# A change to a kernel

A Trainium2 kernel in raw Bass. Each change is traced through the code before it is run; then its result is given, and at the end why.

## The inputs

From the reference program:

~~~python
D_MODEL = 1024
BATCH = 1
SEQ = 512
DEPTH = 2
N_MIXERS = 2
EPS = 1e-6
POOL_WINDOWS = (2, 4, 8, 16)
N_POOL_GROUPS = len(POOL_WINDOWS)
POOL_GROUP_DIM = D_MODEL // N_POOL_GROUPS
HEAD_DIM = 64
N_HEADS = D_MODEL // HEAD_DIM
D_ATTN = N_HEADS * HEAD_DIM
ATTN_PATTERNS = ((128, 1), (512, 4), (2048, 16))
N_ATTN_GROUPS = len(ATTN_PATTERNS)
HEAD_GROUPS = tuple(N_HEADS // N_ATTN_GROUPS + (1 if g < N_HEADS % N_ATTN_GROUPS else 0) for g in range(N_ATTN_GROUPS))
ROPE_THETA = 10000.0
D_FF = -(-8 * D_MODEL // (3 * 256)) * 256
N_POOL_LAYERS = (DEPTH + 1) // 2
N_ATTN_LAYERS = DEPTH // 2
NEG_INF = -1e30
MIX_WIDTH = D_MODEL
SGU_CHUNK = 128
SGU_WIDTH = MIX_WIDTH // 2
SGU_GROUPS = 4
SGU_GROUP_DIM = SGU_WIDTH // SGU_GROUPS
ATT_WIDTH = MIX_WIDTH - SGU_WIDTH
ATT_HEAD_DIM = 64
ATT_HEADS = ATT_WIDTH // ATT_HEAD_DIM
IDX_HEADS = 4
IDX_HEAD_DIM = 64
TOPK_MAX = 256
ROPE_THETA_2 = 500000.0
ROPE_FRACTION = 4
D_FF_2 = 2816
Q_BLOCK = 128
RMS_EPS = 1e-6
def setup_inputs(seed=0):
    out = dict(first_inputs(seed))
    for name, value in second_inputs(seed + 1).items():
        if name != "x":
            out[name + "_2"] = value
    return out
def setup_inputs(seed=0):
    import zlib
    import numpy as np
    out = dict(_drawn_inputs(seed))
    spreads = {}
    factors = {'ada_b_2': 3.999,
     'norm_ffn1_2': 8.0,
     'norm_mix_2': 6.584,
     'sgu_b_2': 8.0,
     'norm_ffn2_2': 8.0,
     'final_norm_2': 2.73}
    for name, (base, spread) in spreads.items():
        noise = np.random.default_rng([zlib.crc32(name.encode()), seed]).standard_normal(out[name].shape)
        drawn = base * np.exp(spread * noise) if base else spread * noise
        out[name] = __import__('jax').numpy.asarray(drawn.astype(out[name].dtype))
    for name, factor in factors.items():
        out[name] = (out[name] * factor).astype(out[name].dtype)
    return out
~~~

## The kernel

This version passes the check below. Parts that the changes do not touch are left out, as marked.

~~~python
from contextlib import ExitStack
import numpy as np
import concourse.bass as bass
from concourse import mybir
P = 128
S = 512
D = 1024
KC = D // P
NB = S // P
DFF = 2816
NF = DFF // P
HD = 64
# ... lines 13 to 15 left out
SLAB = 1024
# ... lines 17 to 21 left out
FR = mybir.dt.float32r
# ... lines 23 to 91 left out
def program(nc, x, norm_mix, norm_ffn, norm_final, pool_w_in, pool_w_group, pool_scale, pool_w_out,
# ... lines 93 to 95 left out
    with ExitStack() as ctx:
# ... lines 97 to 152 left out
        w_hi_more = place("w_hi_more", [P, 2, SLAB], FR, at=ada_at)
        w_lo_more = place("w_lo_more", [P, 2, SLAB], FR, at=ada_at + 2 * SLAB * 4)
# ... lines 155 to 210 left out
        bank = [ctx.enter_context(nc.psum_tensor(f"bank{i}", [P, S], F32)) for i in range(8)]
# ... lines 212 to 221 left out
        s_used = sem("slab_used_by_pe")
# ... lines 223 to 295 left out
        s_sumT = sem("head_sums_turned")
        s_sumA = sem("head_sums_in_token_order")
        s_sumB = sem("head_sums_back")
        s_even = sem("even_chunk_of_a_slab_done")
        s_part = sem("first_part_added_to_x")
        s_ratio = sem("second_mean_over_first_variance")
        s_first = sem("first_half_of_x_turned")
        s_second = sem("second_half_of_x_turned")
        s_gain = sem("final_gain_loaded")
        s_wgt = sem("first_half_of_x_gained")
        s_ssq = sem("token_sum_of_squares_by_act")
        s_ynat2 = sem("y_first_half_scaled_by_act")
        s_t = sem("weight_block_sum_ready")
        s_evac = sem("product_copied_by_act")
        s_comb = sem("products_added")
        s_sil = sem("gate_activated")
        s_mul = sem("gate_times_up_ready")
        s_ssum = sem("h_block_sum_ready")
        s_shi = sem("h_block_sum_hi_ready")
        s_slo = sem("h_block_sum_lo_ready")
        def kview(w):
            return w.rearrange("(k p) c -> p k c", p=P)
        def pairs_of(w, col0, n_pairs):
            v = kview(w)
            return [v[:, 4 * half:4 * half + 4, col0 + 256 * j:col0 + 256 * j + 256]
                    for j in range(n_pairs) for half in range(2)]
        def down_slabs(w):
            v = kview(w)
            return [v[:, 2 * kk:2 * kk + 2, 512 * half:512 * half + 512] for half in range(2) for kk in range(NF // 2)]
        ROTATED = ("q", "k", "iq", "ik")
        A1_GROUPS = [(2, [(kind, 2 * j), (kind, 2 * j + 1)]) for kind in ("q", "k", "v") for j in range(4)]
        A2_GROUPS = [(2, [("iq", 0), ("iq", 1)]), (1, [("ik", 0)])]
        for kind in ("q", "k", "va", "u", "v"):
            A2_GROUPS += [(2, [(kind, 2 * j), (kind, 2 * j + 1)]) for j in range(2)]
        wg = pool_w_group[0].rearrange("g (k p) e -> p (g k) e", p=P)
        n_slabs, n_loads = 0, 0
        N0, R0 = {}, {}
        for name, n in [("pool_in", 8), ("group", 2), ("pool_out", 8), ("ffn0", 66), ("proj0", 24), ("out0", 8),
                        ("ffn1", 66), ("ffn2", 66), ("proj1", 23), ("out1", 8), ("ffn3", 66), ("ffn4", 66),
                        ("proj2", 23), ("out2", 8), ("ffn5", 66)]:
            N0[name], R0[name] = n_slabs, n_loads
            n_slabs += n + (30 if name in [f"ffn{f}" for f in BLOCKED] else 0)
            n_loads += n
        def load_of(n):
            return n - 30 * sum(n >= N0[f"ffn{f}"] + 74 for f in BLOCKED)
        def slab_of(r):
            return r + 30 * sum(r >= R0[f"ffn{f}"] + 44 for f in BLOCKED)
        def raw_slab(n):
            return raw[:, load_of(n) % RAW, :]
        PRODUCT_LOAD = {0: 0, 3: 2, 5: 3}
        PRODUCT_SUM = {1: 1, 2: 2, 4: 3, 6: 4}
# ... lines 347 to 356 stand in the diff
        up_of = [ffn_w_up[0], ffn_w_up[1]] + [None] * 4
        down_of = [ffn_w_down[0], ffn_w_down[1], ffn1_w_out_2[0], ffn2_w_out_2[0], ffn1_w_out_2[1], ffn2_w_out_2[1]]
        for f, w in ((2, ffn1_w_in_2[0]), (3, ffn2_w_in_2[0]), (4, ffn1_w_in_2[1]), (5, ffn2_w_in_2[1])):
            gate_of[f], up_of[f] = w[:, 0:DFF], w[:, DFF:2 * DFF]
        H0 = {name: 8 * i for i, name in enumerate(
            ["n0", "n1", "n2", "attn0", "n3", "n5", "n6", "attn1", "n7", "n8", "n9", "attn2", "n10"])}
        KEPT = [{2: "n5", 3: "n7", 4: "n8", 5: "n10"}[f] for f in BLOCKED]
        HT0 = {name: 8 * i for i, name in enumerate(["n5", "n6", "n7", "n8", "n9", "n10"])}
        SCALED_AFTER = {0: "n0", 1: "n1", 2: "n2", 3: "n3"}
        GAIN_ROW = {0: VEC_ROWS["norm_mix"], 1: VEC_ROWS["norm_ffn"], 2: VEC_ROWS["norm_mix"] + KC, 3: VEC_ROWS["norm_ffn"] + KC}
        X_BANKS = (2, 3, 4, 6)
        def nth(q):
            return q + 1 if q < 4 else q
        def sq_count(q, k):
            return 24 + 2 * k + q - 3 if q in (4, 5) else 8 * (q - 1) + k + 1
        def sum_count(q, k):
            return 7 * (q - 1) + k if q < 4 else (21 + 2 * (k - 1) + q - 3 if q < 6 else 6 * q - 3 + k)
        OT0 = [0, 8, 12]
        SPREAD_BANKS = (6, 7, 4, 5)
        ON0 = [0, 9, 17]
        OUT_BANK = {"pool_out": 4, "out0": 0, "out1": 0, "out2": 0}
        STEP_BANKS = (0, 1, 6, 7)
        MIX_BANKS = (0, 1, 6)
        TILE_U = 15
        SGU_AT = {20: (0, 1), 22: (2, 3)}
        ROUNDS = {12: 1, 13: 1, 14: 2, 15: 3, 16: 3, 17: 2, 18: 2, 19: 2}
        LAST_ROUNDS = {20: 1, 21: 5, 22: 2}
        MIX_ROUNDS = range(0, 8)
        assert sum(ROUNDS.values()) == TOPK // 8 == sum(LAST_ROUNDS.values()) + len(MIX_ROUNDS)
        V0 = [0, 8, 12]
        ACT0 = {"pool": 0} | {f: 8 + NF * f for f in range(6)}
        A0 = []
        for pair_at in range(0, HEAD_GROUPS[0][1], 2):
            for h in (pair_at, pair_at + 1):
                A0.append((h, 0, [(4 * h, 0, 0, 0, P, 0), (4 * h + 1, P, 0, P, 2 * P, P)]))
            for h in (pair_at, pair_at + 1):
                A0.append((h, 3, [(4 * h + 2, 2 * P, P, 0, 2 * P, P), (4 * h + 3, 3 * P, 2 * P, 2 * P, 2 * P, P)]))
        for g in (1, 2):
            for h in range(*HEAD_GROUPS[g]):
                A0.append((h, 0, [(4 * h + r, r * P, r * P, r * P, P, (2 + g) * P) for r in range(4)]))
        LAST_STEP = {h: s for s, (h, _, _) in enumerate(A0)}
        DONE_AT = {s: h for h, s in LAST_STEP.items()}
        V_EARLY = 6
        V_STEP = {12: 6, 15: 7}
        DILATED = HEAD_GROUPS[0][1]
        O_VECTOR = (6, 8, 10, 12)
        ATT = [dict(nh=16, u0=0, h0=0, nu=len(A0), b=a1), dict(nh=8, u0=len(A0), h0=16 - len(O_VECTOR), p0=16, nu=32, b=a2),
               dict(nh=8, u0=len(A0) + 32, h0=24 - len(O_VECTOR), p0=48, nu=32, b=a2)]
        def o_count(h, by_vector):
            return sum((g in O_VECTOR) == by_vector for g in range(h + 1))
# ... lines 407 to 418 left out
        for name in N0:
# ... lines 420 to 422 left out
            elif name.startswith("ffn") and int(name[3:]) not in BLOCKED:
# ... lines 424 to 427 left out
        FILL, at = {}, 2
# ... lines 429 to 448 left out
        def _(sp):
            def load(r, src, i=0, shape=None, wait=True):
                if r >= RAW and wait:
                    last = r - RAW
                    f = next((f for f in BLOCKED if 4 <= last - R0[f"ffn{f}"] < 44), None)
                    if f is None:
                        sp.wait_ge(s_lo, slab_of(last) + 1 + 4 * i)
                    else:
                        blocks_free(f, (last - R0[f"ffn{f}"]) % 4, (last - R0[f"ffn{f}"]) // 4 - 1)
                dst = raw[:, r % RAW, :].rearrange("p (k c) -> p k c", c=shape)
                return sp.dma_start(dst, src).then_inc(s_load[r % RAW], 16)
            def blocks_free(f, x, b):
                if x in (0, 3):
                    sp.wait_ge(s_lo, N0[f"ffn{f}"] + 4 + (1 if x == 0 else 6) + 7 * b)
# ... lines 463 to 471 left out
            def load_ffn(f):
                nb = R0[f"ffn{f}"]
# ... lines 474 to 537 left out
        def _(pool):
# ... lines 539 to 550 left out
            def mix_tables(m):
                pool.wait_ge(s_used, N0[f"proj{m}"])
# ... lines 553 to 566 left out
            def positions(m):
                pool.wait_ge(s_adastep, 8 * N_MOD * (m + 2))
                if 2 * m in BLOCKED:
                    pool.wait_ge(s_used, N0[f"ffn{2 * m}"] + 74)
                pool.dma_start(side["ang"][:, 3, :].bitcast(I32), positions_2[0:1, :].to_broadcast([P, S])).then_inc(s_pos, 16)
            def project_lo(m):
                nb = N0[f"proj{m}"]
# ... lines 574 to 603 left out
        def _(act):
# ... lines 605 to 609 left out
            def split_hi(nb, i=0):
                if nb >= n_slabs:
                    return
                r = load_of(nb)
                act.wait_ge(s_load[r % RAW], 16 * (r // RAW + 1) + 16 * i)
                for m in (1, 2):
                    if nb == N0[f"proj{m}"] + 2:
                        act.wait_ge(s_ik2, 32 * m)
                if nb >= SPL:
                    act.wait_ge(s_used, nb - SPL + 1 + 4 * i)
                nc.scalar.activation(w_hi[:, nb % SPL, :], raw_slab(nb), ACT.Copy).then_inc(s_hi, 1)
# ... lines 621 to 655 left out
            def silu_table():
                nc.scalar.activation(scratch1[:], small[:, 65:66], ACT.Silu)
            def norm_tail(q, hname, shift):
                if q == 5:
                    act.wait_ge(s_ratio, 1)
                    nc.scalar.activation(sd4[:, 0, :], sd4[:, 3, :], ACT.Sqrt, bias=small[:, 65:66])
                    nc.scalar.activation(sd4[:, 2, :], sd4[:, 1, :], ACT.Sqrt).then_inc(s_sd, 1)
                else:
                    act.wait_ge(s_mean, nth(q) - 1)
                    nc.scalar.activation(sd4[:, 0, :], bank[7][:, 0:NB], ACT.Sqrt, bias=small[:, 65:66]).then_inc(s_sd, 1)
                if shift is not None and shift % 72 != 24:
                    silu_table()
                base = H0[hname]
                for k in range(KC):
                    act.wait_ge(s_htmp, HT0[hname] + k + 1)
                    src = h_f[:, k, :] if hname in KEPT else work[:, k % 4, :]
                    if shift is None:
                        nc.scalar.activation(h_hi[:, k, :], src, ACT.Copy).then_inc(s_hhi, 1)
                    else:
                        if k == 0:
                            act.wait_ge(s_mod, 18 if shift < 72 else 36)
                        nc.scalar.activation(h_hi[:, k, :], src, ACT.Identity,
                                             bias=mod[:, shift + k:shift + k + 1]).then_inc(s_hhi, 1)
            def residual_squares(q, ks):
                for k in ks:
                    square_chunk(q, k)
                    if q == 4:
                        square_chunk(5, k)
                    if q in SCALED_AFTER:
                        gained_hi(q, k)
            def act_his(f, kk):
                m = N0[f"ffn{f}"] + 4 + 63
                act.wait_ge(s_mul, 22 * order(f) + 2 * kk + 2)
                if kk < 3:
                    act.wait_ge(s_lo, m + (1, 4, 6)[kk] + 1)
                else:
                    for c in (2 * kk, 2 * kk + 1):
                        act.wait_ge(s_used, m + (1, 2, 4, 5)[(c - 6) // 4] + 1)
                for c in (2 * kk, 2 * kk + 1):
                    nc.scalar.activation(act_hi[:, c, :], act_f[:, c, :], ACT.Copy).then_inc(s_ahi, 1)
            def blocked_ffn(f):
                n, r, o = N0[f"ffn{f}"], R0[f"ffn{f}"], order(f)
                shift = {2: 0, 3: 48, 4: 72, 5: 120}[f]
                l, which = shift // 72, shift % 72 // 48
                def product_hi(p, j, i):
                    m = n + 4 + 7 * p + j
                    if j in PRODUCT_LOAD:
                        x = r + 4 + 4 * p + PRODUCT_LOAD[j]
                        act.wait_ge(s_load[x % RAW], 16 * (x // RAW + 1) + 32 * i)
                        src = raw[:, x % RAW, :]
# ... lines 706 to 713 stand in the diff
                def sum_hi(x):
                    act.wait_ge(s_ssum, 4 * o + x + 1)
                    if x > 1:
                        nc.scalar.activation(s_tile[:, x, 0], sum_f[:, x], ACT.Copy).then_inc(s_shi, 1)
                        return
                    for k in range(4):
                        add = shift_sums[:, l, which, k:k + 1] if x == 0 else mod[:, shift + 4 + k:shift + 5 + k]
                        nc.scalar.activation(s_tile[:, x, 0, k, :], sum_f[:, x, k, :], ACT.Identity, bias=add).then_inc(s_shi, 1)
                def body(p, i, last=False):
                    m, e, muls = n + 4 + 7 * p, 30 * o + 3 * p, 22 * o + 2 * (p + 1)
                    one = bank[(1 + p) % 2]
                    act.wait_ge(s_used, m + 1 + 14 * i)
                    act.wait_ge(s_mul, muls - 1 + 4 * i)
                    nc.scalar.activation(work[:, 0, :], one[:], ACT.Copy).then_inc(s_evac, 1)
                    product_hi(p, 3, i)
                    if last:
                        act_his(f, 0)
                    act.wait_ge(s_used, m + 2 + 14 * i)
                    act.wait_ge(s_mul, muls + 4 * i)
                    nc.scalar.activation(work[:, 1, :], bank[2][:], ACT.Copy).then_inc(s_evac, 1)
                    product_hi(p, 4, i)
                    act.wait_ge(s_used, m + 3 + 14 * i)
                    nc.scalar.activation(work[:, 2, :], one[:], ACT.Copy).then_inc(s_evac, 1)
                    product_hi(p, 5, i)
                    product_hi(p, 6, i)
                    act.wait_ge(s_comb, e + 1 + 6 * i)
                    nc.scalar.activation(work[:, 0, :], work[:, 0, :], ACT.Silu).then_inc(s_sil, 1)
                    if last:
                        act_his(f, 1)
                        split_hi(n + 74)
                        act_his(f, 2)
                        split_hi(n + 75)
                    else:
                        product_hi(p + 1, 0, i)
                        product_hi(p + 1, 1, i)
                    act.wait_ge(s_used, m + 7 + 14 * i)
                    nc.scalar.activation(work[:, 3, :], one[:], ACT.Silu).then_inc(s_sil, 1)
# ... lines 751 to 767 stand in the diff
                body(0, 4)
                body(1, 4, True)
            def ffn(f, q_next):
                nb, at, dt, aa = N0[f"ffn{f}"], AT0[f"ffn{f}"], DT0[f"ffn{f}"], ACT0[f]
                def body(i, first=False):
                    split_hi(nb + 2, i)
                    split_hi(nb + 3, i)
                    if first:
                        deviation(2 * f + 1)
                    for c in range(2):
                        if f < 2:
                            act.wait_ge(s_gate, NF * f + c + 1 + 2 * i)
                            nc.scalar.activation(work[:, c, :], work[:, c, :], ACT.Silu).then_inc(s_actT, 1)
                        else:
                            act.wait_ge(s_used, nb + 2 + 4 * i)
                            nc.scalar.activation(work[:, c, :], bank[c][:], ACT.Silu).then_inc(s_actT, 1)
                    split_hi(nb + 4, i)
                    split_hi(nb + 5, i)
                    for c in range(2):
                        act.wait_ge(s_dveT, dt + c + 1 + 2 * i)
                        nc.scalar.activation(act_hi[:, bass.ds(i * 2 + c, 1), :], work[:, 2 + c:3 + c, :], ACT.Copy).then_inc(s_ahi, 1)
                if f in BLOCKED:
                    blocked_ffn(f)
                    nb += 30
                else:
                    if f < 2:
                        body(0, True)
                    with act.Fori(1 if f < 2 else 0, NF // 2) as i:
                        body(i)
                for s in range(22):
                    if f in BLOCKED and s + 3 < NF // 2:
                        act_his(f, s + 3)
                    if s < 21:
                        split_hi(nb + 44 + s + 2)
                    if f in (2, 4) and s in (17, 19):
                        j = (s - 17) // 2
                        act.wait_ge(s_tab, f - 2 + j + 1)
                        nc.scalar.activation(side["cos"][:, j, :], side["cos"][:, j, :], ACT.Sin).then_inc(s_sin, 1)
                    if 12 <= s < 16 and q_next is not None:
                        residual_squares(q_next, (s - 12,))
                if q_next is None:
                    return
                if q_next not in SCALED_AFTER:
                    root_table()
                residual_squares(q_next, (4, 5, 6))
                split_hi(nb + 67)
                residual_squares(q_next, (7,))
            def out_phase(name, q_next):
                nb = N0[name]
                for j in range(4):
                    split_hi(nb + 2 * j + 2)
                    split_hi(nb + 2 * j + 3)
                    residual_squares(q_next, (2 * j, 2 * j + 1))
            def out_rest(name, q_next):
                nb = N0[name]
                root_table()
                split_hi(nb + 5)
                for j in range(4):
                    if j < 3:
                        split_hi(nb + 6 + j)
                    residual_squares(q_next, (2 * j,))
                    if j == 3:
                        split_hi(nb + 9)
                    residual_squares(q_next, (2 * j + 1,))
            def project(m, groups, bufs):
                nb, at = N0[f"proj{m}"], AT0[f"proj{m}"]
# ... lines 834 to 843 left out
                for g, (slabs, tiles) in enumerate(groups + [(0, [])]):
# ... lines 845 to 848 left out
                    for j in range(slabs):
# ... lines 850 to 852 left out
                        if slot < 23:
                            split_hi(n + 2 + j)
# ... lines 855 to 867 left out
                    if m == 0 and tiles and tiles[0][0] == "v":
                        for _, idx in tiles:
                            act.wait_ge(s_used, n)
# ... lines 871 to 907 left out
                    for kind, idx in tiles:
                        if m == 0 and kind == "v":
                            continue
                        act.wait_ge(s_used, n)
# ... lines 912 to 926 left out
            def mix(m):
                t = ATT[m]
                u0, b_, nu, nh = t["u0"], a2, t["nu"], t["nh"]
                out = N0[f"out{m}"]
# ... lines 931 to 955 left out
                for u in range(nu):
# ... lines 957 to 966 left out
                    if u == 0:
                        split_hi(out + 1)
                    if u in OUT_SPLIT:
                        split_hi(out + OUT_SPLIT[u])
# ... lines 971 to 978 left out
            def dilated_attention():
# ... lines 980 to 1006 left out
                for s in range(n_steps):
                    if s in V_STEP:
                        split_v(V_STEP[s])
                    if s == 9:
                        split_hi(N0["out0"] + 1)
# ... lines 1012 to 1046 left out
            nb = N0["pool_in"]
            split_hi(nb)
            act.wait_ge(s_setup, 1)
            link(nc.scalar.activation(vec[:], bank[5][:, 0:N_VEC], ACT.Copy))
            for k in range(KC):
                gained_hi(0, k)
                if k == 1:
                    split_hi(nb + 1)
# ... lines 1055 to 1058 left out
            split_hi(nb + 2)
            link(nc.scalar.activation(adab[:], bank[5][:, P:P + 2 * N_MOD * KC], ACT.Copy))
            split_hi(nb + 3)
            nc.scalar.activation(cact[:], vec[:, VEC_ROWS["c"]:VEC_ROWS["c"] + KC], ACT.Silu).then_inc(s_vec, 1)
            for j in range(4):
                if j < 3:
                    split_hi(nb + 4 + 2 * j)
# ... lines 1066 to 1068 left out
                if j < 3:
                    split_hi(nb + 5 + 2 * j)
            nb = N0["group"]
            for j in range(2):
                split_hi(nb + j + 2)
                for c in range(4 - 4 * j, 8 - 4 * j):
                    act.wait_ge(s_used, nb + j + 1)
# ... lines 1076 to 1078 left out
            ffn(0, 2)
# ... lines 1080 to 1082 left out
            ffn(1, 4)
# ... lines 1084 to 1086 left out
            for l in range(2):
                q = 5 + 3 * l
                ffn(2 + 2 * l, q + 1)
# ... lines 1090 to 1094 left out
                ffn(3 + 2 * l, q + 3 if l == 0 else None)
# ... lines 1096 to 1117 left out
        def _(dve):
# ... lines 1119 to 1130 left out
            def add_square(q, k):
# ... lines 1132 to 1140 left out
                V.tensor_tensor(total, total, part, ALU.add).then_inc(s_sum, 1)
                if q == 4:
                    add_square(5, k)
            def rstd_columns(q):
                inv = sd4[:, 1, :]
                if q == 5:
                    first = sd4[:, 3, :]
                    dve.wait_ge(s_mean, nth(q) - 1)
                    link(V.tensor_scalar(first, bank[7][:, 0:NB], EPS, None, ALU.add))
# ... lines 1150 to 1164 left out
            def norm_tail(q, hname, gains, shift=None):
# ... lines 1166 to 1171 left out
                for k in range(KC + 1):
# ... lines 1173 to 1177 left out
                    if k:
# ... lines 1179 to 1181 left out
                        V.scalar_tensor_tensor(out=h_lo[:, c, :], in0=normed(c), scalar=sh,
                                               in1=h_hi[:, c, :].bitcast(F32), op0=ALU.add, op1=ALU.subtract)\
                            .then_inc(s_hlo, 1)
            def residual(c, src, gate):
                V.scalar_tensor_tensor(out=xT[:, c, :], in0=src, scalar=1.0 if gate is None else gate[:, c:c + 1],
                                       in1=xT[:, c, :], op0=ALU.mult, op1=ALU.add).then_inc(s_x, 1)
            def act_los(f, kk):
                for c in (2 * kk, 2 * kk + 1):
                    dve.wait_ge(s_ahi, ACT0[f] + c + 1)
                    V.tensor_tensor(act_lo[:, c, :], act_f[:, c, :], act_hi[:, c, :].bitcast(F32), ALU.subtract).then_inc(s_alo, 1)
            def blocked_ffn(f):
                n, r, o = N0[f"ffn{f}"], R0[f"ffn{f}"], order(f)
                shift = {2: 0, 3: 48, 4: 72, 5: 120}[f]
                l, which = shift // 72, shift % 72 // 48
                def loaded(p, x, i):
                    a = r + 4 + 4 * p + x
                    dve.wait_ge(s_load[a % RAW], 16 * (a // RAW + 1) + 32 * i)
                    return raw[:, a % RAW, :]
                def weight_sum(p, j, i):
                    t = 40 * o + 4 * p + 8 * i
                    if j == 1:
                        low, up = loaded(p, 0, i), loaded(p, 1, i)
                        ins = V.tensor_tensor(t_sum[1][:], up, low, ALU.subtract)
                    elif j == 2:
                        up = loaded(p, 3, i)
                        dve.wait_ge(s_t, t + 1)
                        ins = V.tensor_tensor(t_sum[2][:], up, t_sum[1][:], ALU.subtract)
                    elif j == 4:
                        up, low = loaded(p, 3, i), loaded(p, 1, i)
                        ins = V.tensor_tensor(t_sum[4][:], up, low, ALU.subtract)
                    else:
                        up = loaded(p, 2, i)
                        dve.wait_ge(s_t, t + 2)
                        ins = V.tensor_tensor(t_sum[6][:], up, t_sum[2][:], ALU.subtract)
                    ins.then_inc(s_t, 1)
                def product_lo(p, j, i):
                    dve.wait_ge(s_hi, n + 4 + 7 * p + j + 1 + 14 * i)
                    src = raw[:, (r + 4 + 4 * p + PRODUCT_LOAD[j]) % RAW, :] if j in PRODUCT_LOAD else t_sum[j][:]
                    hi, lo = product_slab(f, j)
                    V.tensor_tensor(lo, src, hi.bitcast(F32), ALU.subtract).then_inc(s_lo, 1)
                def sum_lo(x):
                    if x > 1:
                        dve.wait_ge(s_shi, 10 * o + 8 + x - 1)
                        V.tensor_tensor(s_tile[:, x, 1], sum_f[:, x], s_tile[:, x, 0].bitcast(F32), ALU.subtract).then_inc(s_slo, 1)
                        return
                    for k in range(4):
                        dve.wait_ge(s_shi, 10 * o + 4 * x + k + 1)
                        add = shift_sums[:, l, which, k:k + 1] if x == 0 else mod[:, shift + 4 + k:shift + 5 + k]
                        V.scalar_tensor_tensor(out=s_tile[:, x, 1, k, :], in0=sum_f[:, x, k, :], scalar=add,
                                               in1=s_tile[:, x, 0, k, :].bitcast(F32), op0=ALU.add, op1=ALU.subtract).then_inc(s_slo, 1)
                def body(p, i, last=False):
# ... lines 1233 to 1239 stand in the diff
                    def times(at, other, half):
                        dve.wait_ge(s_sil, sil + half + 1 + 4 * i)
                        dve.wait_ge(s_comb, e + 3 + 6 * i)
                        V.tensor_tensor(act_f[:, bass.ds(i * 4 + 2 * b, 2), 256 * half:256 * half + 256],
                                        work[:, at, :].rearrange("p (c s) -> p c s", c=2),
                                        work[:, other, :].rearrange("p (c s) -> p c s", c=2), ALU.mult).then_inc(s_mul, 1)
                    product_lo(p, 3, i)
                    weight_sum(p, 6, i)
                    product_lo(p, 4, i)
# ... lines 1249 to 1264 stand in the diff
                        split_lo(n + 75)
                    else:
                        product_lo(p + 1, 1, i)
                        weight_sum(p + 1, 2, i)
                        product_lo(p + 1, 2, i)
                        weight_sum(p + 1, 4, i)
                    times(3, 1, 1)
                def block(k0, q0):
                    return h_f[:, k0:k0 + 4, q0:q0 + 256]
                split_lo(n + 2)
                V.tensor_tensor(sum_f[:, 0], block(0, 256), block(4, 256), ALU.add).then_inc(s_ssum, 1)
# ... lines 1276 to 1298 stand in the diff
                body(0, 4)
                body(1, 4, True)
            def ffn(f, q_next, gate):
                nb, at, dt, aa = N0[f"ffn{f}"], AT0[f"ffn{f}"], DT0[f"ffn{f}"], ACT0[f]
                late = 1 if f < 2 else 0
                done = N_MOD * f - late
                def ada_half(i, half):
                    dve.wait_ge(s_adaload[half], 16 * (done + 1) + 16 * i)
                    for j in range(4):
                        k = 4 * half + j
                        if k:
                            dve.wait_ge(s_adastep, 8 * done + k + 8 * i)
                        w = ada_w[:, half, j, :]
                        if k == 0:
                            ins = V.tensor_scalar(ada_acc[:], w, cact[:, 0:1], None, ALU.mult)
                        else:
                            ins = V.scalar_tensor_tensor(out=ada_acc[:], in0=w, scalar=cact[:, k:k + 1], in1=ada_acc[:],
                                                         op0=ALU.mult, op1=ALU.add)
                        ins.then_inc(s_adastep, 1)
                def body(i, ada, first=False):
                    split_lo(nb + 2, i)
                    if ada:
                        ada_half(i, 0)
                    split_lo(nb + 3, i)
                    if first:
                        rstd_columns(2 * f + 1)
                        dve.wait_ge(s_spread, 2 * f + 2)
                        V.tensor_copy(rstd_all[:], bank[6][:]).then_inc(s_wide, 1)
                        dve.wait_ge(s_wide, f + 1)
                    if f < 2:
                        for c in range(2):
                            dve.wait_ge(s_used, nb + 2 + 4 * i)
                            V.tensor_tensor(work[:, c, :], bank[c][:], rstd_all[:], ALU.mult).then_inc(s_gate, 1)
                    if ada:
                        ada_half(i, 1)
                    if ada:
                        dve.wait_ge(s_adastep, 8 * done + 8 + 8 * i)
                        V.transpose(ada_turned[:].rearrange("p b r -> p (b r)"), ada_acc[:]).then_inc(s_adaturn, 1)
                        dve.wait_ge(s_adaturn, done + 1 + i)
                        V.tensor_reduce(ada_cols[:], ada_turned[:], AX_X, ALU.add).then_inc(s_adacols, 1)
                    split_lo(nb + 4, i)
                    split_lo(nb + 5, i)
                    dve.wait_ge(s_alo, aa + 2 * i)
                    if f < 2:
                        for c in range(2):
                            dve.wait_ge(s_used, nb + 4 + 4 * i)
                            V.tensor_tensor(work[:, 2 + c, :], bank[2 + c][:], rstd_all[:], ALU.mult).then_inc(s_up, 1)
                    for c in range(2):
                        dve.wait_ge(s_actT, at + c + 1 + 2 * i)
                        if f < 2:
                            dve.wait_ge(s_up, NF * f + c + 1 + 2 * i)
                            V.tensor_tensor(work[:, 2 + c, :], work[:, 2 + c, :], work[:, c, :], ALU.mult).then_inc(s_dveT, 1)
                        else:
                            dve.wait_ge(s_used, nb + 4 + 4 * i)
# ... lines 1353 to 1357 left out
                    if ada:
                        dve.wait_ge(s_adamm, done + 1 + i)
                        for r in range(4):
                            rows = slice(32 * r, 32 * r + 32)
                            ins = V.tensor_tensor(mod[rows, bass.ds(i * 4 + 4 * done, 4)],
                                                  bank[5][rows, 0:S // 32].rearrange("p (j r) -> p r j", r=4)[:, r, :],
                                                  adab[rows, bass.ds(i * 4 + 4 * done, 4)], ALU.add)
# ... lines 1365 to 1387 left out
                def down_done(half, c):
                    if c < 3:
                        dve.wait_ge(s_down, 6 * f + 3 * half + c + 1)
                    else:
                        dve.wait_ge(s_used, nb + 44 + 11 * (half + 1))
# ... lines 1393 to 1425 left out
            def modulation_gains(l):
                m = 72 * l
                dve.wait_ge(s_mod, 18 * (l + 1))
                for n, (vecname, sc) in enumerate((("f1", 8), ("mix2", 32), ("f2", 56))):
                    r = VEC_ROWS[vecname] + 8 * l
                    ins = V.scalar_tensor_tensor(out=coefs[:, l, n, :], in0=mod[:, m + sc:m + sc + 8], scalar=1.0,
                                                 in1=vec[:, r:r + 8], op0=ALU.add, op1=ALU.mult)
# ... lines 1433 to 1435 left out
                for n, s in enumerate((0, 48)):
                    V.tensor_tensor(shift_sums[:, l, n, :], mod[:, m + s:m + s + 4], mod[:, m + s + 4:m + s + 8], ALU.add)
                V.tensor_scalar(coefs[:, l, 3, :], mod[:, m + 16:m + 24], 0.5, None, ALU.mult)
                link(V.tensor_scalar(coefs[:, l, 4, :], mod[:, m + 64:m + 72], 0.5, None, ALU.mult))
            def out_phase(name, q_next, gate):
                nb, dt = N0[name], DT0[name]
                for j in range(4):
# ... lines 1443 to 1445 left out
                    for c in (2 * j, 2 * j + 1):
                        dve.wait_ge(s_used, nb + 2 * j + 2)
# ... lines 1448 to 1454 left out
            def rope_tables(m, step):
# ... lines 1456 to 1463 left out
                if step % 2:
                    magic = 1.5 * 2.0 ** 23
                    link(V.tensor_scalar(t, ang, 1.0 / (2.0 * np.pi), quarter, ALU.mult, ALU.add))
                    link(V.tensor_scalar(t, t, magic, None, ALU.add))
                    link(V.tensor_scalar(t, t, -magic, None, ALU.add))
                    return
                src = ang
                for part in two_pi_parts():
                    link(V.scalar_tensor_tensor(out=r, in0=t, scalar=-part, in1=src, op0=ALU.mult, op1=ALU.add))
                    src = r
                if quarter:
                    link(V.tensor_scalar(r, r, float(np.pi / 2), None, ALU.add))
                V.tensor_scalar(side["cos"][:, j, :], r, pi, -pi, ALU.min, ALU.max).then_inc(s_tab, 1)
                dve.wait_ge(s_tab, 2 * (m - 1) + j + 1)
            def project(m, groups, bufs):
                nb = N0[f"proj{m}"]
# ... lines 1480 to 1503 left out
                def posts(tiles):
# ... lines 1505 to 1507 left out
                    for kind, idx in tiles:
# ... lines 1509 to 1526 left out
                        V.tensor_tensor(rot, rot, bufs["turned"][:], ALU.add).then_inc(s_rot, 1)
# ... lines 1528 to 1554 left out
                def index_sums(x0):
                    for x in (x0, x0 + 1):
# ... lines 1557 to 1564 left out
                        V.scalar_tensor_tensor(out=w, in0=work[:, x % 2, 0:(b + 1) * P], scalar=bufs["wi"][:, b, h:h + 1],
                                               in1=bufs["causal"][:, TRI[b]:TRI[b + 1]] if h == 0 else w,
                                               op0=ALU.mult, op1=ALU.add).then_inc(s_idx, 1)
# ... lines 1568 to 1632 left out
            def sgu(m, bufs, g):
# ... lines 1634 to 1637 left out
                link(V.tensor_tensor(dst.rearrange("p (n t) -> p n t", t=P), mixed[:].rearrange("p (n t) -> p n t", t=P),
                                     bufs["bbc"][:, g:g + 1, :].to_broadcast([P, NB, P]), ALU.add))
# ... lines 1640 to 1645 left out
            def mask_scores(m, u):
# ... lines 1647 to 1652 left out
                V.tensor_tensor_reduce(out=scores, in0=scores,
                                       in1=a2["masks"][:, 0, TRI[b]:TRI[b + 1]], scale=-(HD ** -0.5), scalar=3e38,
                                       op0=ALU.add, op1=ALU.min, accum_out=a2["nmx"][:, u:u + 1]).then_inc(s_masked, 1)
            def mix(m, gate):
                t = ATT[m]
                u0, bufs, nu, nh = t["u0"], a2, t["nu"], t["nh"]
                out = N0[f"out{m}"]
# ... lines 1660 to 1688 left out
                def add_part(c):
                    if c % 2 == 0:
                        dve.wait_ge(s_even, 8 * (m - 1) + c // 2 + 1)
                    else:
                        dve.wait_ge(s_used, out + c // 2 + 1)
                    V.scalar_tensor_tensor(out=xT[:, c, :], in0=bank[7 - 2 * (c % 2)][:], scalar=gate[:, c:c + 1],
                                           in1=xT[:, c, :], op0=ALU.mult, op1=ALU.add).then_inc(s_part, 1)
# ... lines 1696 to 1725 left out
            def out_rest(name, q_next, gate):
                nb, e = N0[name], 8 * (int(name[3:]) - 1) + 4
                split_lo(nb + 5)
                for j in range(4):
                    if j < 3:
                        split_lo(nb + 6 + j)
                    for c in (2 * j, 2 * j + 1):
                        if c % 2 == 0:
                            dve.wait_ge(s_even, e + j + 1)
                        else:
                            dve.wait_ge(s_used, nb + 4 + j + 1)
# ... lines 1737 to 1740 left out
            def mask_step(s):
                dve.wait_ge(s_scmm, s + 1)
                for u, _, _, off, n, mask in A0[s][2]:
                    scores = bank[STEP_BANKS[s % 4]][:, off:off + n]
                    ins = V.tensor_tensor_reduce(out=scores, in0=scores, in1=a1["masks"][:, mask:mask + n], scale=-(HD ** -0.5),
                                                 scalar=3e38, op0=ALU.add, op1=ALU.min, accum_out=sum_col(0, u))
                ins.then_inc(s_masked, 1)
            def dilated_attention():
# ... lines 1749 to 1762 left out
                for s in range(n_steps):
                    if s in V_STEP:
                        split_v(V_STEP[s])
                    if s == 10:
                        split_lo(N0["out0"] + 1)
# ... lines 1768 to 1794 left out
                for g, (lo, hi) in enumerate(HEAD_GROUPS):
                    last = V.tensor_reduce(F[:, 3, :, g:g + 1], ex[:, :, lo:hi], AX_X, ALU.add)
                link(last)
                link(V.tensor_reduce(tot, wsum, AX_X, ALU.add))
# ... lines 1799 to 1827 left out
            link(V.tensor_reduce(quarter_sum[:, 0:32], ident.rearrange("p (g c) -> p c g", c=32), AX_X, ALU.add))
            link(V.tensor_copy(quarter_sum[:, 32:P].rearrange("p (n c) -> p n c", c=32),
                               quarter_sum[:, 0:32].unsqueeze(1).to_broadcast([P, 3, 32])))
            nb = N0["pool_in"]
# ... lines 1832 to 1853 left out
            def window(j, n):
# ... lines 1855 to 1858 left out
                for step in range(g + 1):
                    sh, dst = 2 ** step, winA[:, step % 2, :]
                    before = winA[:, (step - 1) % 2, :] if step else uP[:, c, :]
                    link(V.tensor_tensor(dst[:, 16:16 + S], before[:, 16:16 + S], before[:, 16 - sh:16 + S - sh], ALU.add))
# ... lines 1863 to 1872 left out
            for j in range(4):
                dve.wait_ge(s_used, nb + 2 * j + 2)
# ... lines 1875 to 1885 left out
            nb = N0["group"]
# ... lines 1887 to 1894 left out
            ffn(0, 2, None)
# ... lines 1896 to 1898 left out
            ffn(1, 4, None)
            norm_tail(5, "n5", coefs[:, 0, 0, :], 0)
            for l in range(2):
                q = 5 + 3 * l
                ffn(2 + 2 * l, q + 1, coefs[:, l, 3, :])
# ... lines 1904 to 1908 left out
                ffn(3 + 2 * l, q + 3 if l == 0 else None, coefs[:, l, 4, :])
# ... lines 1910 to 1914 left out
            link(V.tensor_tensor_reduce(out=work[:, 2, :], in0=bank[4 + b][:], in1=work[:, 3, :], scale=1.0, scalar=0.0,
                                        op0=ALU.mult, op1=ALU.add, accum_out=token_sums[:, NB + b:NB + b + 1]))
            dve.wait_ge(s_ssq, NB + 3)
            V.tensor_tensor(token_sums[:, 2 * NB:3 * NB], token_sums[:, 0:NB], token_sums[:, NB:2 * NB], ALU.add).then_inc(s_ratio, 1)
# ... lines 1919 to 1925 left out
        def _(pe):
# ... lines 1927 to 1937 left out
            def first_pair(nb, banks, mh, ml, hi_ready, lo_ready, between=None):
                def both(k, parts):
                    hi, lo = slab(nb + k // 4, 256)
                    for c in range(2):
# ... lines 1942 to 1946 left out
                        else:
                            ins = T.matmul(dst, wh, ml[:, k, :], start=False, stop=k == KC - 1)
                            if k % 4 == 3 and c == 1:
                                ins.then_inc(s_used, 1)
# ... lines 1951 to 1961 left out
            def half_pair(nb, half, banks, mh, ml, ready=None, i=0, midway=None):
# ... lines 1963 to 1975 left out
                ins.then_inc(s_used, 1)
# ... lines 1977 to 2015 left out
            def blocked_ffn(f, hname):
                n, o = N0[f"ffn{f}"], order(f)
# ... lines 2018 to 2024 left out
                def product(p, j, i):
                    m, e, b = n + 4 + 7 * p + j, 30 * o + 3 * p, p + 1
                    one = bank[(1 + p) % 2]
                    dst = (one, bank[2], one, bank[3], one, bank[2], one)[j]
# ... lines 2029 to 2039 left out
                    if isinstance(i, int) and i == 0 and p == 0 and j in (1, 2, 4, 5):
# ... lines 2041 to 2051 left out
                    ins.then_inc(s_used, 1)
# ... lines 2053 to 2065 left out
            def ffn(f, hname):
                nb, at, dt, aa = N0[f"ffn{f}"], AT0[f"ffn{f}"], DT0[f"ffn{f}"], ACT0[f]
                late = 1 if f < 2 else 0
                done = N_MOD * f - late
                def body(i, ada, first=False):
# ... lines 2071 to 2088 left out
                    if ada:
                        pe.wait_ge(s_adacols, done + 1 + i)
                        if f or not isinstance(i, int):
# ... lines 2092 to 2110 left out
                def down(half, kk, i=0, loop=False, signal=False):
# ... lines 2112 to 2128 left out
                    ins.then_inc(s_used, 1)
# ... lines 2130 to 2142 left out
            def out_phase(name, mh, ml, ready, free, between=None):
                nb, dt = N0[name], DT0[name]
# ... lines 2145 to 2155 left out
            def project(m, groups, bufs, hname):
                nb, at = N0[f"proj{m}"], AT0[f"proj{m}"]
# ... lines 2158 to 2198 left out
                for g, (slabs, tiles) in enumerate(groups):
# ... lines 2200 to 2217 left out
                    else:
# ... lines 2219 to 2223 left out
                        ins.then_inc(s_used, 1)
# ... lines 2225 to 2277 left out
            def first_part(m, step):
                i, c, j = step // 8, step // 4 % 2, step % 4
                n = N0[f"out{m}"] + i
# ... lines 2281 to 2295 left out
                if step % 8 == 7:
                    ins.then_inc(s_used, 1)
# ... lines 2298 to 2351 left out
            def out_rest(m):
                nb, end = N0[f"out{m}"] + 4, ATT[m]["u0"] + ATT[m]["nu"]
                pe.wait_ge(s_pt, end)
                pe.wait_ge(s_exp, end)
                for i in range(4):
# ... lines 2357 to 2368 left out
                    ins.then_inc(s_used, 1)
# ... lines 2370 to 2464 left out
            nb = N0["pool_in"]
# ... lines 2466 to 2472 left out
            nb = N0["group"]
            pe.wait_ge(s_ones, 3)
            for j in range(2):
# ... lines 2476 to 2489 left out
                ins.then_inc(s_used, 1)
            out_phase("pool_out", act_hi, act_lo, (s_alo, 0), [(s_alo, 4)])
            ffn(0, "n1")
# ... lines 2493 to 2496 left out
            ffn(1, "n3")
            mean(5)
            for l in range(2):
                q = 5 + 3 * l
                ffn(2 + 2 * l, ["n5", "n8"][l])
# ... lines 2502 to 2506 left out
                ffn(3 + 2 * l, ["n7", "n10"][l])
# ... lines 2508 to 2538 left out
~~~

## The check

Each version is built for the chip and then run in the instruction-level simulator with its race detector on. The run must end, and the outputs must be finite and agree with the reference within bounds. A version can fail by a data race, a semaphore race, a deadlock, NaN or inf, wrong values, a read of memory that it has not written, or a refusal by the build. The simulator fills memory that was never written with NaN and refuses most reads of bytes that still belong to an earlier tile.

## Change 1, to the kernel above

~~~diff
--- before.py
+++ after.py
@@ -347,10 +347,10 @@
         SLOT_BACK = (3, 3, 3, 7, 4, 4, 4)
         def product_slab(f, j):
             q = (0, 1, 2, 3, 0, 1, 2)[j]
-            if q < 2:
-                q = (N0[f"ffn{f}"] + q) % 2
+            if q > 1:
+                q = (N0[f"ffn{f}"] + 3 - q) % 2
                 return w_hi[:, q, :], w_lo[:, q, :]
-            return w_hi_more[:, q - 2, :], w_lo_more[:, q - 2, :]
+            return w_hi_more[:, q, :], w_lo_more[:, q, :]
         def order(f):
             return BLOCKED.index(f)
         gate_of = [ffn_w_gate[0], ffn_w_gate[1]] + [None] * 4
@@ -706,8 +706,9 @@
                     else:
                         act.wait_ge(s_t, 40 * o + 4 * p + PRODUCT_SUM[j] + 8 * i)
                         src = t_sum[j][:]
-                    if p == 0 and j < 2 and isinstance(i, int) and i == 0:
-                        act.wait_ge(s_used, n + 2 + j + 1)
+                    if p == 0 and j < 3 and isinstance(i, int) and i == 0:
+                        if j == 2:
+                            act.wait_ge(s_used, n + 4)
                     else:
                         act.wait_ge(s_used, m - SLOT_BACK[j] + 1 + 14 * i)
                     nc.scalar.activation(product_slab(f, j)[0], src, ACT.Copy).then_inc(s_hi, 1)
@@ -751,17 +752,18 @@
                     if not last:
                         product_hi(p + 1, 2, i)
                 split_hi(n + 2)
+                split_hi(n + 3)
+                product_hi(0, 0, 0)
                 sum_hi(0)
                 sum_hi(1)
-                split_hi(n + 3)
+                product_hi(0, 1, 0)
                 for c in range(2):
                     act.wait_ge(s_used, n + 2)
                     act.wait_ge(s_hlo, H0[{2: "n5", 3: "n7", 4: "n8", 5: "n10"}[f]] + KC)
                     nc.scalar.activation(work[:, c, :], bank[c][:], ACT.Silu).then_inc(s_sil, 1)
                 sum_hi(2)
+                product_hi(0, 2, 0)
                 sum_hi(3)
-                for j in range(3):
-                    product_hi(0, j, 0)
                 with act.Fori(0, 4) as i:
                     body(0, i)
                     body(1, i)
@@ -1233,7 +1235,7 @@
                     m, e, b = n + 4 + 7 * p, 30 * o + 3 * p, p + 1
                     one = bank[(1 + p) % 2]
                     sil = 22 * o + 2 * b
-                    def add(at, src, j, copied, nth_sum):
+                    def add(at, src, j, copied):
                         dve.wait_ge(s_evac, e + copied + 6 * i)
                         dve.wait_ge(s_used, m + j + 1 + 14 * i)
                         V.tensor_tensor(work[:, at, :], work[:, at, :], src[:], ALU.add).then_inc(s_comb, 1)
@@ -1249,16 +1251,16 @@
                     if last:
                         act_los(f, 0)
                     product_lo(p, 5, i)
-                    add(0, bank[3], 3, 1, 1)
+                    add(0, bank[3], 3, 1)
                     product_lo(p, 6, i)
-                    add(1, one, 4, 2, 2)
+                    add(1, one, 4, 2)
                     if last:
                         act_los(f, 1)
                         split_lo(n + 74)
                     else:
                         weight_sum(p + 1, 1, i)
                         product_lo(p + 1, 0, i)
-                    add(2, bank[2], 5, 3, 3)
+                    add(2, bank[2], 5, 3)
                     times(0, 2, 0)
                     if last:
                         act_los(f, 2)
@@ -1276,23 +1278,23 @@
                 dve.wait_ge(s_ssum, 4 * o + 1)
                 V.tensor_tensor(sum_f[:, 1], sum_f[:, 0], block(0, 0), ALU.subtract).then_inc(s_ssum, 1)
                 split_lo(n + 3)
+                weight_sum(0, 1, 0)
+                product_lo(0, 0, 0)
+                sum_lo(0)
                 V.tensor_tensor(sum_f[:, 2], block(0, 0), block(0, 256), ALU.subtract).then_inc(s_ssum, 1)
+                product_lo(0, 1, 0)
                 dve.wait_ge(s_ssum, 4 * o + 2)
                 V.tensor_tensor(sum_f[:, 3], block(4, 0), sum_f[:, 1], ALU.subtract).then_inc(s_ssum, 1)
-                sum_lo(0)
                 sum_lo(1)
-                weight_sum(0, 1, 0)
-                sum_lo(2)
-                sum_lo(3)
                 weight_sum(0, 2, 0)
-                product_lo(0, 0, 0)
                 for c in range(2):
                     dve.wait_ge(s_sil, 22 * o + c + 1)
                     dve.wait_ge(s_used, n + 4)
                     V.tensor_tensor(act_f[:, c, :], work[:, c, :], bank[2 + c][:], ALU.mult).then_inc(s_mul, 1)
-                product_lo(0, 1, 0)
+                weight_sum(0, 4, 0)
                 product_lo(0, 2, 0)
-                weight_sum(0, 4, 0)
+                sum_lo(2)
+                sum_lo(3)
                 with dve.Fori(0, 4) as i:
                     body(0, i)
                     body(1, i)
~~~

### Trace

1. The diff, hunk by hunk.
- `product_slab`: q 0 and 1 move to `w_hi_more`/`w_lo_more` [0], [1]; q 2 and 3 move to `w_hi`/`w_lo` slots (N0+1)%2 and N0%2.
- `product_hi`: the first trip's waits on `s_used` change. j 0 and 1 have none, j 2 waits n+4.
- ACT `blocked_ffn` prologue: `split_hi(n + 3)` and the three first products are reordered around `sum_hi`.
- DVE `add`: parameter `nth_sum` goes, and three calls follow.
- DVE prologue: `weight_sum`, `product_lo`, `sum_lo` and the two `act_f` products are reordered. Touches `t_sum`, `s_tile`, `sum_f`, `s_t`, `s_lo`, `s_ssum`, `s_slo`, `s_mul`.

2. Slots. `(0, 1, 2, 3, 0, 1, 2)[j]` now gives j0 more[0], j1 more[1], j2 w[(n+1)%2], j3 w[n%2], j4 more[0], j5 more[1], j6 w[(n+1)%2]. The map from q to four distinct slots is still one to one. Reuse distances are therefore 3, 3, 3, 7, 4, 4, 4, as in `SLOT_BACK`. For block 1, j=0: slab n+11 waits s_used n+9; more[0] was last used by j4 of block 0, slab n+8, whose use makes the count n+9. That is exact. Shapes are all [P, SLAB].

3. Is the first write of each slot safe? j2 writes w[(n+1)%2], which held slab n+3; its wait `act.wait_ge(s_used, n + 4)` means slab n+3 is consumed. j3 writes w[n%2], which held n+2. Its own wait is only n+7-7+1 = n+1, but `body` has `act.wait_ge(s_used, m + 1 + 14 * i)` = n+5 before it on the same in-order engine. j4, slab n+8, waits n+5, which is j0 consumed. j5 waits n+6, j1 consumed. The low halves follow because `product_lo` waits `s_hi` for that product.

4. j0 and j1 write more[0] and more[1] with no wait of their own. `split_hi(n + 3)` stands before them and waits s_used n+2, so the tensor engine has started this FFN and used two slabs. What else lives at `ada_at`? The name suggests `ada_w`; the printed `blocked_ffn` has no ada steps, while ordinary bodies do. `norm_tail` waits `s_mod` at 18 or 36 before the first hidden chunk, which follows the ada reads.
The table load in `positions` waits `s_used` at N0+74 for a blocked even FFN, so it lands after all the products. Its vector reader precedes the next FFN's normalization on one queue. With an earlier blocked FFN, all its products were used long before. Nothing printed lives in the region between n+2 and n+4 and not later. The full placement list is left out.

5. The tail. `split_hi(n + 74)` writes w[n%2] after s_used n+73; the slot's last product is j3 of block 9, slab n+70. `split_hi(n + 75)` writes w[(n+1)%2] after s_used n+74; the last product there is j6, slab n+73, whose use brings the count to n+74. Exactly enough, and the same count that `m + 7` needs right after, so no new cycle comes from it.

6. Raw ring. `16 * (a // RAW + 1) + 32 * i` with eight loads per trip gives RAW = 4. Load r+7 needs s_lo n+4, that is `split_lo(n + 3)`, which precedes `weight_sum(0, 1, 0)` on DVE. The next load into x=0 waits s_lo n+5 by `blocks_free`, the low half of j0. Could it overwrite data that `weight_sum` 1 still reads? `weight_sum(0, 1, 0)` is issued before `product_lo(0, 0, 0)`, whose increment the load awaits. x=3 waits n+10, after j5; sums 2 and 4 come earlier. The waits for x=1 and 2 are left out, and sum 4 only moves ahead of lo 2.

7. Deadlock, by hand for the prologue.
ACT: n+2; n+3 (s_used n+2); hi0; sum_hi 0 (s_ssum 1); sum_hi 1 (2); hi1 (s_t 1); two Silu; sum_hi 2 (3); hi2 (s_t 2, s_used n+4); sum_hi 3 (4).
DVE: lo n+2; ssum 1, 2; lo n+3; weight 1; lo0; sum_lo 0; ssum 3; lo1; ssum 4; sum_lo 1; weight 2; the two multiplies; weight 4; lo2; sum_lo 2, 3.
lo0 needs hi0, which needs only loads. sum_lo 0 needs sum_hi 0, which needs ssum 1, already made. lo1 needs hi1, needing ssum 2 and s_t 1, both earlier. The multiplies need Silu and s_used n+4, which needs lo n+3, already done. lo2 needs hi2: s_t 2 precedes it. The four sums end before the loop without any product. There is no cycle.

8. Counter orders. `s_hi` and `s_lo` rise as n+2, n+3, 0, 1, 2; `s_t` as 1, 2, 4; `s_shi` and `s_slo` as x = 0, 1, 2, 3; each by its one engine in order. So the absolute thresholds keep their meaning. `weight_sum(0, 2)` has `dve.wait_ge(s_t, t + 1)`, and the fourth `sum_f` waits 4o+2, which covers its read of `sum_f[:, 1]`.

9. Sums 2 and 3 now come after lo2. Could TensorE read `s_tile` too soon? Its product has a guard `p == 0 and j in (1, 2, 4, 5)` at i == 0, four products for four sums; its body is left out. Waits on `s_slo` would fit, as the counts are unchanged.

10. `product_lo(0, 1, 0)` now precedes the multiplies, and product j=1 writes bank[2], which the c=0 multiply reads. The old order put lo1 after those reads, so `s_lo` alone could have ordered them. The Trainium skill's PSUM page says TensorE writing a bank that VectorE reads at once is a collision. Does another wait hold product 1? The lines between `dst = (...)` and the matmuls are left out. That code computes e and b = p+1; 22o+2b is the form of ACT's `muls`, so a wait on `s_mul` there is possible but not seen. bank[3] is safe: lo3 follows the multiplies. This place stays open.

11. `add` is called with four arguments everywhere, and its printed body never used the fifth. `t_sum` rewrites still follow their readers: `weight_sum(1, 1)` follows lo1, which waited for hi1. The `if`/`else` in `product_hi` nests rightly: the `else` belongs to the outer condition.

12. Weighing. Slots, the ring for x=0 and 3, counters and the ACT and DVE wait graph of the prologue close on printed lines. The riskiest new access is hi0 into more[0], closed by s_used n+2 through `split_hi(n + 3)` and by the `s_mod` wait. The open places are the left-out waits for x=1 and 2, the left-out placement list and TensorE's own waits, chiefly bank[2] for product 1; a fault there would be a data race. Printed lines show no fault, so a pass is forecast.

Verdict before the run: it passes the check (chance of passing: 71 in 100).

### Result

The version passed the check. It also gave the right result on a Trainium2 chip.

## Why change 1 passed

A near version failed with a data race:

~~~text
RaceCondition: Single-core race (core 0)
WRITE(raw_52) without proper synchronization with prior op READ(raw_52) which is DVE instruction #2031, but this WRITE is only synchronized with DVE instructions through #2030. The current op is SDMA packets on HWDGE queue of SP (qSPDynamicHW) engines 0,1,2,3,4,5,6,7,8,9,10,11,12,13,14,15 (#363 on engine 0).
Prior Instruction I-7246 : DVE TensorTensor wait:S[slab_loaded_slot2]>=1408 out=[dt.float32@t_sum1_81_set:[[1024, 128], [1, 1024]]] in=[dt.float32@raw_52_set+2048:[[4096, 128], [1, 1024]], dt.float32@raw_52_set+1024:[[4096, 128], [1, 1024]]] op=AluOpType.subtract  update:S[weight_block_sum_ready]++1
[cut]
~~~

From that version to this one:

~~~diff
--- before.py
+++ after.py
@@ -1279,6 +1279,6 @@
                 V.tensor_tensor(sum_f[:, 1], sum_f[:, 0], block(0, 0), ALU.subtract).then_inc(s_ssum, 1)
                 split_lo(n + 3)
+                weight_sum(0, 1, 0)
                 product_lo(0, 0, 0)
-                weight_sum(0, 1, 0)
                 sum_lo(0)
                 V.tensor_tensor(sum_f[:, 2], block(0, 0), block(0, 256), ALU.subtract).then_inc(s_ssum, 1)
~~~

The easiest place to break was the raw-slab ring in the DVE prologue. `weight_sum(0, 1, 0)` reads loads r+4 and r+5. A new load into the x=0 slot waits only for the count from `blocks_free`: `N0[f"ffn{f}"] + 4 + (1 if x == 0 else 6) + 7 * b`, which is n+5 at b=0. `split_lo(n + 3)` leaves `s_lo` at n+4, and `product_lo(0, 0, 0)` makes it n+5. The count therefore covers only vector reads made by that product or issued before it. This version issues `weight_sum(0, 1, 0)` first.

The near version swaps those two lines. Its message shows it: the read is DVE #2031, while the write is synchronized only through #2030, evidently `product_lo(0, 0, 0)`. The racing read writes `t_sum1_81_set`, reads raw at +2048 and +1024 (slots 2 and 1), and waits 1408. That value is 16 * 88, so the load is 350 = r+5 with r = 345, the start of `ffn4`; r+4 = 349 sits in slot 1. The overwriting DMA is likely load 353 = r+8, the next x=0 load.

The rule comes from the code and the message: a refill wait on one counter value protects only reads that precede the increment reaching it.

The trace in hindsight. The forecast was right. Step 6 decided it: the x=0 refill waits n+5, and "`weight_sum(0, 1, 0)` is issued before `product_lo(0, 0, 0)`, whose increment the load awaits". The near version's race is exactly that order reversed. RAW = 4 agrees with the message's 4096-wide raw rows over 1024-wide slabs. 

Step 4 rested on the left-out placement list and guessed where the `positions` buffer lies. Steps 9 and 10 rested on the left-out TensorE guards, and step 6 left the x=1 and x=2 waits unseen. For this build the simulator's pass settles those doubts, the bank[2] one among them, without showing which lines close them; the chip run adds a right result only.

To carry over. When reads of a ring buffer are reordered around a step whose increment releases a slot, list every read of that slot and check that each is issued before the compute instruction whose increment the refill awaits, on the same engine, or is waited for by that engine before it, including reads by sums that signal another semaphore.
